# A change to a kernel

A Trainium2 kernel in Tile. Each change is traced through the code before it is run; then its result is given, and at the end why.

## The reference

~~~python
import math
import jax, jax.numpy as jnp
from jax import lax
import numpy as np
D_MODEL = 1024
BATCH = 1
SEQ = 256
DEPTH = 1
N_HEADS = 8
HEAD_DIM = 64
ATTN_WIDTH = N_HEADS * HEAD_DIM
MOBA_BLOCK = 256
MOBA_TOPK = 3
Q_CHUNK = 64
ROPE_THETA = 500000.0
ROT_DIM = HEAD_DIM // 4
CONV_GROUPS = 8
CONV_WIDTH = 512
CONV_K = 3
D_FF = 2816
FFN_CONV_K = 3
GATE_WIDTH = 2 * D_MODEL
IN_WIDTH = 3 * ATTN_WIDTH + 3 * CONV_WIDTH + GATE_WIDTH
DEEPNORM_ALPHA = (2.0 * DEPTH) ** 0.25
DEEPNORM_BETA = (8.0 * DEPTH) ** -0.25
LN_EPS = 1e-5
kernel_name = "hybrid_moba_shortconv_convffn_deepnorm"
def layer_norm(x, g, b):
    xf = x.astype(jnp.float32)
    mu = jnp.mean(xf, axis=-1, keepdims=True)
    var = jnp.mean(jnp.square(xf - mu), axis=-1, keepdims=True)
    y = (xf - mu) * lax.rsqrt(var + LN_EPS) * g.astype(jnp.float32) + b.astype(jnp.float32)
    return y.astype(x.dtype)
def causal_dwconv(x, w):
    k = w.shape[0]
    return lax.conv_general_dilated(
        x, w[:, None, :].astype(x.dtype), window_strides=(1,), padding=[(k - 1, 0)],
        dimension_numbers=("NWC", "WIO", "NWC"), feature_group_count=x.shape[-1])
def rope_tables(positions, dtype):
    inv_freq = ROPE_THETA ** (-jnp.arange(0, ROT_DIM, 2, dtype=jnp.float32) / ROT_DIM)
    ang = positions.astype(jnp.float32)[..., None] * inv_freq
    return jnp.cos(ang)[:, :, None, :].astype(dtype), jnp.sin(ang)[:, :, None, :].astype(dtype)
def apply_partial_rope(x, cos, sin):
    xr, xp = x[..., :ROT_DIM], x[..., ROT_DIM:]
    x1, x2 = xr[..., :ROT_DIM // 2], xr[..., ROT_DIM // 2:]
    rot = jnp.concatenate([x1 * cos - x2 * sin, x2 * cos + x1 * sin], axis=-1)
    return jnp.concatenate([rot, xp], axis=-1)
def moba_attention(q, k, v):
    bsz, s, h, dh = q.shape
    nb = -(-s // MOBA_BLOCK)
    s_pad = nb * MOBA_BLOCK
    pad = ((0, 0), (0, s_pad - s), (0, 0), (0, 0))
    k_blk = jnp.pad(k, pad).reshape(bsz, nb, MOBA_BLOCK, h, dh).transpose(0, 3, 1, 2, 4)
    v_blk = jnp.pad(v, pad).reshape(bsz, nb, MOBA_BLOCK, h, dh).transpose(0, 3, 1, 2, 4)
    k_mean = jnp.mean(k_blk.astype(jnp.float32), axis=3)
    topk = min(MOBA_TOPK, nb)
    scale = 1.0 / math.sqrt(dh)
    nqc = s // Q_CHUNK
    q_c = q.reshape(bsz, nqc, Q_CHUNK, h, dh).transpose(0, 1, 3, 2, 4).reshape(bsz * nqc, h, Q_CHUNK, dh)
    b_idx = jnp.repeat(jnp.arange(bsz, dtype=jnp.int32), nqc)
    c_idx = jnp.tile(jnp.arange(nqc, dtype=jnp.int32), bsz)
    head_ix = jnp.arange(h)[:, None, None]
    blk_ids = jnp.arange(nb, dtype=jnp.int32)
    in_blk = jnp.arange(MOBA_BLOCK, dtype=jnp.int32)
    in_chunk = jnp.arange(Q_CHUNK, dtype=jnp.int32)
    def chunk_body(args):
        qc, b, c = args
        kb, vb, km = k_blk[b], v_blk[b], k_mean[b]
        q_pos = c * Q_CHUNK + in_chunk
        own = (c * Q_CHUNK) // MOBA_BLOCK
        s_blk = jnp.einsum("hqd,hnd->hqn", qc.astype(jnp.float32), km)
        s_blk = jnp.where((blk_ids < own)[None, None, :], s_blk, -jnp.inf)
        _, sel = lax.top_k(s_blk, topk)
        valid = sel < own
        k_sel = kb[head_ix, sel]
        v_sel = vb[head_ix, sel]
        s_sel = jnp.einsum("hqd,hqjtd->hqjt", qc, k_sel, preferred_element_type=jnp.float32) * scale
        s_sel = jnp.where(valid[..., None], s_sel, -jnp.inf).reshape(h, Q_CHUNK, topk * MOBA_BLOCK)
        k_own = lax.dynamic_index_in_dim(kb, own, axis=1, keepdims=False)
        v_own = lax.dynamic_index_in_dim(vb, own, axis=1, keepdims=False)
        s_own = jnp.einsum("hqd,htd->hqt", qc, k_own, preferred_element_type=jnp.float32) * scale
        key_pos = own * MOBA_BLOCK + in_blk
        s_own = jnp.where(key_pos[None, None, :] <= q_pos[None, :, None], s_own, -jnp.inf)
        p = jax.nn.softmax(jnp.concatenate([s_sel, s_own], axis=-1), axis=-1).astype(v.dtype)
        p_sel = p[..., :topk * MOBA_BLOCK].reshape(h, Q_CHUNK, topk, MOBA_BLOCK)
        p_own = p[..., topk * MOBA_BLOCK:]
        return (jnp.einsum("hqjt,hqjtd->hqd", p_sel, v_sel)
                + jnp.einsum("hqt,htd->hqd", p_own, v_own))
    o = lax.map(chunk_body, (q_c, b_idx, c_idx))
    return o.reshape(bsz, nqc, h, Q_CHUNK, dh).transpose(0, 1, 3, 2, 4).reshape(bsz, s, h * dh)
def setup_inputs(seed: int = 0) -> dict:
    key = jax.random.key(seed)
    ks = jax.random.split(key, 16)
    f32 = jnp.float32
    nrm = lambda k, shape, s: jax.random.normal(k, shape, f32) * s
    return {
        "x": jax.random.normal(ks[0], (BATCH, SEQ, D_MODEL), f32),
        "positions": jnp.broadcast_to(jnp.arange(SEQ, dtype=jnp.int32), (BATCH, SEQ)),
        "w_in": nrm(ks[1], (DEPTH, D_MODEL, IN_WIDTH), D_MODEL ** -0.5),
        "b_gate": nrm(ks[2], (DEPTH, GATE_WIDTH), 0.1),
        "w_attn_out": nrm(ks[3], (DEPTH, ATTN_WIDTH, D_MODEL), ATTN_WIDTH ** -0.5),
        "conv_w_mix": nrm(ks[4], (DEPTH, CONV_K, CONV_WIDTH), CONV_K ** -0.5),
        "w_conv_out": nrm(ks[5], (DEPTH, CONV_WIDTH, D_MODEL), CONV_WIDTH ** -0.5),
        "w_o": nrm(ks[6], (DEPTH, D_MODEL, D_MODEL), DEEPNORM_BETA * D_MODEL ** -0.5),
        "ln1_g": 1.0 + nrm(ks[7], (DEPTH, D_MODEL), 0.02),
        "ln1_b": nrm(ks[8], (DEPTH, D_MODEL), 0.02),
        "w_up": nrm(ks[9], (DEPTH, D_MODEL, 2 * D_FF), D_MODEL ** -0.5),
        "conv_w_ffn": nrm(ks[10], (DEPTH, FFN_CONV_K, 2 * D_FF), FFN_CONV_K ** -0.5),
        "w_down": nrm(ks[11], (DEPTH, D_FF, D_MODEL), DEEPNORM_BETA * D_FF ** -0.5),
        "ln2_g": 1.0 + nrm(ks[12], (DEPTH, D_MODEL), 0.02),
        "ln2_b": nrm(ks[13], (DEPTH, D_MODEL), 0.02),
    }
def reference(x, positions, w_in, b_gate, w_attn_out, conv_w_mix, w_conv_out, w_o,
              ln1_g, ln1_b, w_up, conv_w_ffn, w_down, ln2_g, ln2_b):
    bsz, s, _ = x.shape
    cos, sin = rope_tables(positions, x.dtype)
    a = ATTN_WIDTH
    c = CONV_WIDTH
    for l in range(DEPTH):
        proj = x @ w_in[l]
        q = proj[..., 0:a].reshape(bsz, s, N_HEADS, HEAD_DIM)
        k = proj[..., a:2 * a].reshape(bsz, s, N_HEADS, HEAD_DIM)
        v = proj[..., 2 * a:3 * a].reshape(bsz, s, N_HEADS, HEAD_DIM)
        off = 3 * a
        gate_b = proj[..., off:off + c]
        gate_c = proj[..., off + c:off + 2 * c]
        h_in = proj[..., off + 2 * c:off + 3 * c]
        gates = jax.nn.sigmoid(proj[..., off + 3 * c:] + b_gate[l])
        g_att, g_cnv = gates[..., :D_MODEL], gates[..., D_MODEL:]
        q = apply_partial_rope(q, cos, sin)
        k = apply_partial_rope(k, cos, sin)
        y_att = moba_attention(q, k, v) @ w_attn_out[l]
        y_cnv = (gate_b * causal_dwconv(gate_c * h_in, conv_w_mix[l])) @ w_conv_out[l]
        mix = (g_att * y_att + g_cnv * y_cnv) @ w_o[l]
        x = layer_norm(DEEPNORM_ALPHA * x + mix, ln1_g[l], ln1_b[l])
        u = causal_dwconv(x @ w_up[l], conv_w_ffn[l])
        f = (jax.nn.silu(u[..., :D_FF]) * u[..., D_FF:]) @ w_down[l]
        x = layer_norm(DEEPNORM_ALPHA * x + f, ln2_g[l], ln2_b[l])
    return x
_drawn_inputs = setup_inputs
def setup_inputs(seed=0):
    import zlib
    import numpy as np
    out = dict(_drawn_inputs(seed))
    spreads = {}
    factors = {'b_gate': 5.188, 'ln1_g': 2.749, 'ln1_b': 2.867, 'ln2_g': 2.891, 'ln2_b': 2.747}
    for name, (base, spread) in spreads.items():
        noise = np.random.default_rng([zlib.crc32(name.encode()), seed]).standard_normal(out[name].shape)
        drawn = base * np.exp(spread * noise) if base else spread * noise
        out[name] = __import__('jax').numpy.asarray(drawn.astype(out[name].dtype))
    for name, factor in factors.items():
        out[name] = (out[name] * factor).astype(out[name].dtype)
    return out
~~~

## The kernel

This version passes the check below. Parts that the changes do not touch are left out, as marked.

~~~python
import math
from contextlib import ExitStack
import concourse.bass as bass
import concourse.tile as tile
from concourse import mybir
from concourse._compat import with_exitstack
F32 = mybir.dt.float32
F32R = mybir.dt.float32r
BF16 = mybir.dt.bfloat16
I32 = mybir.dt.int32
AF = mybir.ActivationFunctionType
ALU = mybir.AluOpType
P = 128
S = 256
D = 1024
KT = D // P
H = 8
HD = 64
AW = 512
CW = 512
DFF = 2816
NP = DFF // P
ALPHA = 2.0 ** 0.25
EPS = 1e-5
SCALE = 1.0 / math.sqrt(HD)
NEG = -1e30
INV_FREQ = [1.0, 0.1939227432012558, 0.03760603070259094, 0.007292664609849453,
            0.0014142135623842478, 0.00027424818836152554, 5.318295734468848e-05,
            1.0313385246263351e-05]
TWO_PI = 6.283185307179586
PI_LO = 3.1415925
MAGIC = 12582912.0
def two_pi_parts(n, bits):
    parts, rest = [], TWO_PI
    for _ in range(n):
        e = math.floor(math.log2(rest))
        q = 2.0 ** (e - bits + 1)
        c = math.floor(rest / q) * q
        parts.append(c)
        rest -= c
    parts.append(rest)
    return parts
CHUNK = 2048
PIECES = {0: (0, 768, 1280, 1792), 1: (0, 768, 1792)}
OFF_B, OFF_C, OFF_H, OFF_G = 3 * AW, 3 * AW + CW, 3 * AW + 2 * CW, 3 * AW + 3 * CW
TAIL = 8
LAST = 4
def plan():
    chunks, units, first = [], [], {}
    def chunk(*us):
        c, off = len(chunks), 0
        chunks.append([])
        for k, n, blocks in us:
            chunks[c].append(len(units))
            units.append((c, off, k, n, blocks))
            off += k * n
        assert off <= CHUNK
    def mark(name):
        first[name] = len(units)
    def cols(w, c0):
        chunk(*[(8, P, [(w, 0, 8, c0 + u * P, c0 + (u + 1) * P)]) for u in range(2)])
    def rows(w, k):
        chunk(*[(1, D, [(w, k + u, k + u + 1, 0, D)]) for u in range(2)])
# ... lines 64 to 83 left out
    for half in range(2):
        chunk(*[(2, 512, [("w_up", k, k + 1, c, c + 256) for k in (4 * half + 2 * u, 4 * half + 2 * u + 1)
                          for c in (0, DFF)]) for u in range(2)])
    for c in range(1, NP // 2):
        mark(("ug", c))
        cols("w_up", c * 256)
        mark(("uv", c))
        cols("w_up", DFF + c * 256)
        d = c - 1
        if 0 <= 2 * d < NP - TAIL:
            mark(("dn", d))
            rows("w_dn", 2 * d)
    for d in range((NP - TAIL) // 2, NP // 2):
        if ("dn", d) not in first:
            mark(("dn", d))
            rows("w_dn", 2 * d)
    return chunks, units, first
def transfers(chunks, units):
    out, at = [], 0
    for c, us in enumerate(chunks):
        end = units[us[-1]][1] + units[us[-1]][2] * units[us[-1]][3]
        cuts = PIECES.get(c, (0, end))
        assert cuts[-1] == end
        out.append([])
        for a, b in zip(cuts, cuts[1:]):
            out[c].append((a, b, at))
            at += P * (b - a)
    return out
@with_exitstack
def layer_kernel(ctx: ExitStack, tc: tile.TileContext, x, wpack, cpack, ln1_g, ln1_b, ln2_g, ln2_b, out):
    nc = tc.nc
    cst = ctx.enter_context(tc.tile_pool(name="cst", bufs=1))
    big = ctx.enter_context(tc.tile_pool(name="big", bufs=1))
    wp = ctx.enter_context(tc.tile_pool(name="wp", bufs=1))
    tmp = ctx.enter_context(tc.tile_pool(name="tmp", bufs=1))
    psum = ctx.enter_context(tc.tile_pool(name="psum", bufs=4, space=bass.MemoryType.PSUM))
    single = ExitStack()
    ps_pool = single.enter_context(tc.tile_pool(name="ps", bufs=4, space=bass.MemoryType.PSUM))
    ctx.enter_context(tc.manual_schedule())
    def acc_bank(name):
        return psum.tile([P, 512], F32, tag="acc", name=name)
    def ps_bank(name):
        return ps_pool.tile([P, 512], F32, tag="ps", name=name)
    def scratch(shape, name, bufs=None, tag="scr"):
        return tmp.tile(shape, F32, tag=tag, name=name, bufs=bufs or 6)
    xr = big.tile([P, 2, D], F32, tag="x", name="xr")
    RAW_BUFS, HL_BUFS = 3, 9
    chunks, plan_units, U = plan()
    blocks = transfers(chunks, plan_units)
    units = [dict(chunk=c, off=off, shape=(k, n), h=None, l=None) for c, off, k, n, _ in plan_units]
    raws = []
    XR_CHUNK = 20
    def issue_dma(c):
        while len(raws) <= c and len(raws) < len(chunks):
            i = len(raws)
            t = wp.tile([P, CHUNK], F32, tag="raw", name=f"raw{i}", bufs=RAW_BUFS)
            raws.append(t)
            for a, b, off in blocks[i]:
                nc.sync.dma_start(t[:, a:b], wpack[off:off + P * (b - a)].rearrange("(p n) -> p n", p=P))
            if i == XR_CHUNK:
                nc.sync.dma_start(xr, x[0].rearrange("(t p) d -> p t d", p=P))
    LAST_UNITS = [U[("dn", i // 2)] + i % 2 for i in range(NP - LAST, NP)]
    rowsum = cst.tile([P, LAST], F32, name="rowsum")
    unread = []
    def alloc(u, part, tag):
        k, n = units[u]["shape"]
        units[u][part] = wp.tile([P, k, n], F32R, tag=tag, name=f"{tag}{u}", bufs=HL_BUFS)
    def split_start(u):
        issue_dma(units[u]["chunk"] + RAW_BUFS - 1)
        alloc(u, "h", "wh")
        alloc(u, "l", "wl")
    def split_h(u):
        issue_dma(units[u]["chunk"] + RAW_BUFS - 1)
        alloc(u, "h", "wh")
        nc.scalar.activation(units[u]["h"], raw_of(u), AF.Copy)
        if u in LAST_UNITS:
            j = LAST_UNITS.index(u)
            if j == 0:
                unread.append(big.tile([P, LAST, 512], F32, tag="x", name="unread"))
            nc.scalar.activation(unread[0][:, j], raw_of(u)[:, 0, 512:D], AF.Copy, accum_out=rowsum[:, j:j + 1])
    def split_l(u):
        alloc(u, "l", "wl")
        nc.vector.tensor_tensor(units[u]["l"], raw_of(u), units[u]["h"].bitcast(F32), op=ALU.subtract)
    def raw_of(u):
        un = units[u]
        k, n = un["shape"]
        return raws[un["chunk"]][:, un["off"]:un["off"] + k * n].rearrange("p (k n) -> p k n", k=k)
    def split_part(u, k0, k1, eng=None):
        un = units[u]
        hl_split(un["h"][:, k0:k1], un["l"][:, k0:k1], raw_of(u)[:, k0:k1], eng)
    def split(u, eng=None):
        if u < len(units) and units[u]["h"] is None:
            split_start(u)
            split_part(u, 0, units[u]["shape"][0], eng)
        elif u < len(units) and units[u]["l"] is None:
            split_l(u)
    def low(l, src, h):
        nc.vector.tensor_tensor(l, src, h.bitcast(F32), op=ALU.subtract)
    def hl_split(h, l, src, eng=None):
        nc.scalar.activation(h, src, AF.Copy)
        (eng or nc.vector).tensor_tensor(l, src, h.bitcast(F32), op=ALU.subtract)
    ident = cst.tile([P, P], F32, name="ident")
    nc.gpsimd.memset(ident, 0.0)
    nc.gpsimd.affine_select(out=ident, in_=ident, compare_op=ALU.not_equal, fill=1.0, base=0,
                            pattern=[[-1, P]], channel_multiplier=1)
    issue_dma(1)
    warm = ps_bank("warm")
    def warm_up(n):
        some = nc.const_aps.tensor(1.0, (P, P), BF16)
        for i in range(n):
            nc.tensor.matmul(warm[:, 0:P], some, some, start=True, stop=True)
    warm_up(33)
    mask = cst.tile([P, 384], F32, name="mask")
    for c in range(3):
        nc.gpsimd.memset(mask[:, c * P:(c + 1) * P], 0.0)
    nc.gpsimd.affine_select(out=mask[:, 256:384], in_=mask[:, 256:384], compare_op=ALU.is_ge, fill=NEG, base=0,
                            pattern=[[-1, P]], channel_multiplier=1)
    nc.gpsimd.affine_select(out=mask[:, 0:128], in_=mask[:, 0:128], compare_op=ALU.is_ge, fill=NEG, base=0,
                            pattern=[[-1, P]], channel_multiplier=1)
    MASK = [mask[:, 0:128], mask[:, 128:384]]
    PCOL = [slice(0, 128), slice(128, 384)]
    neghalf = cst.tile([P, 1], F32, name="neghalf")
    nc.gpsimd.memset(neghalf, -0.5)
    neghalf2 = cst.tile([P, 1], F32, name="neghalf2")
    ones32 = cst.tile([P, 2], F32, name="ones32")
    nc.gpsimd.memset(ones32, 1.0)
    ones = cst.tile([P, 2], F32R, name="ones")
    invf = cst.tile([P, 8], F32, name="invf")
    for i, f in enumerate(INV_FREQ):
        nc.gpsimd.memset(invf[:, i:i + 1], f)
    consts = cst.tile([P, 162], F32, name="consts")
    nc.sync.dma_start(consts, cpack)
    posi = consts[:, 160:162].bitcast(I32)
    xT = big.tile([P, KT, 2, S], F32R, tag="xT", name="xT")
    xh, xl = xT[:, :, 0], xT[:, :, 1]
    def w_ffn(tap, j):
        return consts[:, tap * 44 + j:tap * 44 + j + 1]
    def bias_gate(j):
        return consts[:, 132 + j:133 + j]
    def w_mix(tap, j):
        return consts[:, 148 + tap * 4 + j:149 + tap * 4 + j]
    cs = cst.tile([P, 2, 2, 8], F32, name="cs")
    RT = {}
    def rope_tables(part):
# ... lines 228 to 231 left out
        if part == 1:
            n, r = RT["n"], RT["r"]
            for c in parts[1:]:
                nc.vector.scalar_tensor_tensor(r, n, -c, r, op0=ALU.mult, op1=ALU.add)
            nc.vector.tensor_scalar(r[:, 0], r[:, 0], math.pi / 2, None, op0=ALU.add)
            nc.vector.tensor_scalar(r, r, PI_LO, -PI_LO, op0=ALU.min, op1=ALU.max)
            return
        posf = cst.tile([P, 2], F32, name="posf")
        nc.vector.tensor_copy(posf, posi)
        ang = cst.tile([P, 2, 8], F32, name="ang")
        nc.vector.tensor_tensor(ang, posf[:, :, None].to_broadcast([P, 2, 8]),
                                invf[:, None, :].to_broadcast([P, 2, 8]), op=ALU.mult)
        n = RT["n"] = cst.tile([P, 2, 2, 8], F32, name="nrev")
        r = RT["r"] = cst.tile([P, 2, 2, 8], F32, name="rrem")
        for f, ph in ((0, 0.25), (1, 0.0)):
            nc.vector.tensor_scalar(n[:, f], ang, 1.0 / TWO_PI, ph, op0=ALU.mult, op1=ALU.add)
        nc.vector.tensor_scalar(n, n, MAGIC, MAGIC, op0=ALU.add, op1=ALU.subtract)
        for f in range(2):
            nc.vector.scalar_tensor_tensor(r[:, f], n[:, f], -parts[0], ang, op0=ALU.mult, op1=ALU.add)
    def mm3(o, ah, al, bh, bl, start, stop):
        nc.tensor.matmul(o, ah, bh, start=start, stop=False)
        nc.tensor.matmul(o, ah, bl, start=False, stop=False)
        nc.tensor.matmul(o, al, bh, start=False, stop=stop)
    def unit_rows(u, k0, banks, ah, al, first, last, ts=(0, 1)):
        un = units[u]
        nk = un["shape"][0]
        for t in ts:
            for k in range(nk):
                mm3(banks[t], ah[:, k0 + k, t * P:(t + 1) * P], al[:, k0 + k, t * P:(t + 1) * P],
                    un["h"][:, k, :], un["l"][:, k, :], first and k == 0, last and k == nk - 1)
    def cols_wide(u, bank, b, n0=0):
        un = units[u]
        for k in range(un["h"].shape[1]):
            nc.tensor.matmul(bank, un["h"][:, k, n0:n0 + P], b[:, k].rearrange("p a s -> p (a s)"), start=k == 0, stop=False)
    def cols_narrow(u, bank, b, n0=0):
        un = units[u]
        nk = un["l"].shape[1]
        for k in range(nk):
            nc.tensor.matmul(bank[:, 0:S], un["l"][:, k, n0:n0 + P], b[:, k, 0], start=False, stop=k == nk - 1)
    def cols_pair(u, second, banks, b):
        cols_wide(u, banks[-1], b)
        if second:
            cols_narrow(u - 1, banks[0], b)
            cols_narrow(u, banks[1], b)
    LA = 4
    qk = big.tile([P, 2, 2, AW], F32, tag="rows", name="qk")
    qkT = big.tile([P, 2, KT, S], F32R, tag="b16", name="qkT")
    vpt = big.tile([P, 3584], F32R, tag="c16", name="vpt")
    vp = vpt[:, 0:2048].rearrange("p (t g n) -> p t g n", t=2, g=4)
    PT = vpt[:, 2048:3584].rearrange("p (a j n) -> p a j n", a=2, j=2)
    aT = big.tile([P, 4, 2, S], F32R, tag="d8", name="aT")
    yT = big.tile([P, 4, 2, S], F32R, tag="e8", name="yT")
    def rope(t):
        xv = qk[:, t].rearrange("p a (h d) -> p (a h) d", d=HD)[:, :, 0:16].rearrange("p h (i f) -> p h i f", i=2)
        a = scratch([P, 16, 2, 8], f"ra{t}")
        b = scratch([P, 16, 2, 8], f"rb{t}")
        co = cs[:, 0, t][:, None, None, :].to_broadcast([P, 16, 2, 8])
        si = cs[:, 1, t][:, None, None, :].to_broadcast([P, 16, 2, 8])
        nc.vector.tensor_tensor(a, xv, co, op=ALU.mult)
        nc.vector.tensor_tensor(b, xv, si, op=ALU.mult)
        nc.vector.tensor_tensor(xv[:, :, 0, :], a[:, :, 0, :], b[:, :, 1, :], op=ALU.subtract)
        nc.vector.tensor_tensor(xv[:, :, 1, :], a[:, :, 1, :], b[:, :, 0, :], op=ALU.add)
    def qk_transpose(g2):
        b = ps_bank(f"qkt{g2}")
        for gi in range(2):
            g = 2 * g2 + gi
            for t in range(2):
                nc.tensor.transpose(b[:, gi * 256 + t * P:gi * 256 + (t + 1) * P],
                                    qk[:, t, g // 4, (g % 4) * P:(g % 4 + 1) * P], ident)
        QB[g2] = b.rearrange("p (g t) -> p g t", g=2)
    QB = {}
    def qk_h(g2):
        nc.scalar.activation(qkT[:, 0, 2 * g2:2 * g2 + 2, :], QB[g2], AF.Copy)
    def qk_l(g2):
        low(qkT[:, 1, 2 * g2:2 * g2 + 2, :], QB[g2], qkT[:, 0, 2 * g2:2 * g2 + 2, :])
    SB, SM, PR = {}, {}, {}
    def scores(ps):
        for p in ps:
            SB[p] = [ps_bank(f"s{p}_{j}") for j in range(2)]
        for t in range(2):
            n = (t + 1) * P
            for p in ps:
                for a, b in ((0, slice(0, 2)), (1, 0)) if t == 0 else ((0, 0), (0, 1), (1, 0)):
                    for j in range(2):
                        hs = slice(j * HD, (j + 1) * HD)
                        o = SB[p][j][:, t * 256:t * 256 + n]
                        if t == 0 and a == 0:
# ... lines 319 to 321 left out
    def masks_low(p):
        SM["lo", p] = scratch([P, 2, P], f"lo{p}", tag="fc", bufs=4)
        for j in range(2):
            nc.scalar.activation(SM["lo", p][:, j], SB[p][j][:, 128:256], AF.Copy)
        nc.gpsimd.tensor_tensor(SM["lo", p], SM["lo", p], MASK[0][:, None, :].to_broadcast([P, 2, P]), op=ALU.add)
    def masked(p):
        st = tmp.tile([P, 16], F32, tag="st", name=f"st{p}", bufs=4)
        if p == 2:
            SM["late"] = big.tile([P, 2, 2, 384], F32, tag="rows", name="sm23")
        sm = scratch([P, 2, 384], f"sm{p}", tag="pr", bufs=2) if p < 2 else SM["late"][:, p - 2]
        for t in (1, 0):
            for j in range(2):
                nc.vector.tensor_tensor_reduce(
                    out=sm[:, j, PCOL[t]], in0=SB[p][j][:, t * 256:t * 256 + P * (t + 1)],
                    in1=MASK[1] if t else SM["lo", p][:, j], scale=SCALE,
                    scalar=-3.0e38, op0=ALU.add, op1=ALU.max, accum_out=st[:, 2 * t + j:2 * t + j + 1])
        nc.vector.tensor_scalar(st[:, 4:8], st[:, 0:4], -1.0, None, op0=ALU.mult)
        SM[p] = (sm, st)
    def exps(p):
        sm, st = SM[p]
        for t in range(2):
            for j in range(2):
                i = 2 * t + j
                nc.scalar.activation(sm[:, j, PCOL[t]], sm[:, j, PCOL[t]], AF.Exp, bias=st[:, 4 + i:5 + i],
                                     accum_out=st[:, 8 + i:9 + i])
        PR[p] = (sm, st)
    def normalize(p):
        pr, st = PR[p]
        nc.vector.reciprocal(st[:, 12:16], st[:, 8:12])
        for t in range(2):
            for j in range(2):
                i = 2 * t + j
                nc.vector.tensor_scalar(pr[:, j, PCOL[t]], pr[:, j, PCOL[t]], st[:, 12 + i:13 + i], None, op0=ALU.mult)
    def probs_T(p):
        pr = PR[p][0]
        for j in range(2):
            b = ps_bank(f"ptp{p}_{j}")
            nc.tensor.transpose(b[:, 0:128], pr[:, j, 256:384], ident)
            nc.tensor.transpose(b[:, 128:256], pr[:, j, 0:128], ident)
            nc.tensor.transpose(b[:, 256:384], pr[:, j, 128:256], ident)
            PR[p, j] = b
    def probs_h(p, j):
        nc.scalar.activation(PT[:, 0, j], PR[p, j][:, 0:384], AF.Copy)
    def probs_l(p, j):
        low(PT[:, 1, j], PR[p, j][:, 0:384], PT[:, 0, j])
    def attend(p):
        PR[p, "o"] = [ps_bank(f"av{p}_{j}") for j in range(2)]
        for j in range(2):
            b = PR[p, "o"][j]
            js = slice(j * P, (j + 1) * P)
            nc.tensor.matmul(b, vp[:, 0, p, js], PT[:, :, j, 128:384], start=True, stop=False)
            nc.tensor.matmul(b.rearrange("p (a q) -> p a q", a=2)[:, :, 128:256], vp[:, 1, p, js], PT[:, :, j, 0:128],
                             start=False, stop=True)
    def attend_out(p):
        c = PR[p, "c"] = scratch([P, 2, S], f"ac{p}")
        for j in range(2):
            b, hs, ls = PR[p, "o"][j], slice(j * HD, (j + 1) * HD), slice((1 - j) * HD, (2 - j) * HD)
            nc.scalar.activation(c[hs, 0], b[hs, S:2 * S], AF.Copy)
            nc.scalar.activation(c[hs, 1], b[ls, 0:S], AF.Copy)
        nc.gpsimd.tensor_tensor(c[:, 0], c[:, 0], c[:, 1], op=ALU.add)
    def attend_sum(p):
        c = PR[p, "c"]
        for j in range(2):
            hs = slice(j * HD, (j + 1) * HD)
            nc.vector.tensor_tensor(c[hs, 0], PR[p, "o"][j][hs, 0:S], c[hs, 0], op=ALU.add)
    def attend_h(p):
        nc.scalar.activation(aT[:, p, 0, :], PR[p, "c"][:, 0], AF.Copy)
    def attend_l(p):
        low(aT[:, p, 1, :], PR[p, "c"][:, 0], aT[:, p, 0, :])
    beside = {}
    def at(u, part, f, *a):
        beside.setdefault(u, {}).setdefault(part, []).append((f, a))
    def at_once(u, part, f, *a):
        beside.setdefault(u, {}).setdefault(part, []).insert(0, (f, a))
    done = {"h": 0, "l": 0}
    SPLIT_LAST = U["up0"]
    def slot(u, products=None):
        if products:
            products()
        mine = beside.pop(u, {})
        for f, a in mine.get("pe", []) + mine.get("act", []):
            f(*a)
        while done["h"] <= min(u + LA + 1, SPLIT_LAST):
            if units[done["h"]]["h"] is None:
                split_h(done["h"])
            done["h"] += 1
        for f, a in mine.get("first", []):
            f(*a)
        while done["l"] <= min(u + LA, SPLIT_LAST):
            if units[done["l"]]["l"] is None:
                split_l(done["l"])
            done["l"] += 1
        for f, a in mine.get("dve", []):
            f(*a)
    def evac_rows(i, banks):
        for t in range(2):
            nc.scalar.activation(qk[:, t, i, :], banks[t], AF.Copy)
    def evac_v(banks):
        for t in range(2):
            b = banks[t].rearrange("p (g j d) -> p g j d", g=4, j=2)
            o = vp[:, t].rearrange("p g (a d) -> p g a d", d=HD)
            hl_split(o[:, :, 0:4:3], o[:, :, 1:3], b)
# ... lines 424 to 446 left out
    def x_split(k):
        issue_dma(k + RAW_BUFS - 1)
        hl_split(xh[:, k, :], xl[:, k, :], raws[k][:, 0:S])
    def qkv_split(k):
        if k < KT:
            x_split(k)
            u = U["qkv"] + 3 * k + 1
            if k < 3:
                split_start(u)
                split_part(u, 0, 1)
                split_part(u, 1, 2)
            split(u)
            split(u + 1)
    def qkv_weights(k, m):
        ua, ub = (units[U["qkv"] + 3 * k + 1 + e] for e in range(2))
        return (ub["h"][:, 0, :], ub["l"][:, 0, :]) if m == 2 else (ua["h"][:, m, :], ua["l"][:, m, :])
    banks = [[acc_bank(f"{m}{t}") for t in range(2)] for m in "qk"] + [[ps_bank(f"v{t}") for t in range(2)]]
    def qkv_passes(k, m, ts, ps):
        wh, wl = qkv_weights(k, m)
        for t in ts:
            for p in ps:
                nc.tensor.matmul(banks[m][t], (xl if p == 2 else xh)[:, k, t * P:(t + 1) * P], wl if p == 1 else wh,
                                 start=k == 0 and p == 0, stop=k == KT - 1 and p == 2)
# ... lines 470 to 499 left out
    CB = {}
    def conv_sum_act(nm, pr, e):
        if e == 0:
            CB["s", nm, pr] = scratch([P, 2, S], f"c{nm}{pr}")
        nc.scalar.activation(CB["s", nm, pr][:, e], CB[nm, pr][e][:, S:2 * S], AF.Copy)
    def conv_sum_dve(nm, pr, e):
        s = CB["s", nm, pr][:, e]
        nc.vector.tensor_tensor(s, CB[nm, pr][e][:, 0:S], s, op=ALU.add)
    def conv1(pr):
        z = scratch([P, 2, S + 2], f"z{pr}", tag="z", bufs=1)
        nc.vector.memset(z[:, :, 0:2], 0.0)
        nc.vector.tensor_tensor(z[:, :, 2:S + 2], CB["s", "c", pr], CB["s", "h", pr], op=ALU.mult)
        CB["z", pr] = z
    def conv2_act(pr, e):
        if e == 0:
            CB["t", pr] = scratch([P, 2, S], f"ct{pr}")
        nc.scalar.activation(CB["t", pr][:, e], CB["z", pr][:, e, 2:S + 2], AF.Copy, scale=w_mix(2, 2 * pr + e))
    def conv2_dve(pr, e):
        z, t = CB["z", pr], CB["t", pr]
        for tap in (1, 0):
            nc.vector.scalar_tensor_tensor(t[:, e], z[:, e, tap:S + tap], w_mix(tap, 2 * pr + e), t[:, e],
                                           op0=ALU.mult, op1=ALU.add)
    def conv3(pr):
        t = CB["t", pr]
        nc.vector.tensor_tensor(t, CB["s", "b", pr], t, op=ALU.mult)
    def conv4_act(pr):
        nc.scalar.activation(yT[:, 2 * pr:2 * pr + 2, 0, :], CB["t", pr], AF.Copy)
    def conv4_dve(pr):
        low(yT[:, 2 * pr:2 * pr + 2, 1, :], CB["t", pr], yT[:, 2 * pr:2 * pr + 2, 0, :])
# ... lines 529 to 540 left out
    GB = {}
    gates = None
    def gate_sum_act(j):
        g = GB["s", j] = scratch([P, S], f"gs{j}", tag="gs", bufs=3)
        nc.scalar.activation(g, GB[j][:, S:2 * S], AF.Copy)
    def gate_sum_dve(j):
        g = GB["s", j]
        nc.vector.tensor_tensor(g, GB.pop(j)[:, 0:S], g, op=ALU.add)
    def gate(j):
        nc.scalar.activation(gates[:, j % 8, j // 8, :], GB.pop(("s", j)), AF.Sigmoid, bias=bias_gate(j))
# ... lines 551 to 555 left out
    def two_units(u, names):
        banks = []
        for e in range(2):
            banks.append(acc_bank(names[e]))
            slot(u + e, lambda: cols_pair(u + e, e == 1, banks, xT))
        return banks
# ... lines 562 to 564 left out
    for j in range(0, 16, 2):
        if j == 2:
            gates = big.tile([P, 8, 2, S], F32, tag="b16", name="gates")
        GB[j], GB[j + 1] = two_units(U[("g", 0)] + j, [f"g{j + e}" for e in range(2)])
    mT = big.tile([P, 2, KT, S], F32R, tag="c16", name="mT")
    single.close()
    pairs = ctx.enter_context(tc.tile_pool(name="pairs", bufs=2, space=bass.MemoryType.PSUM))
    def ps_pair(name):
        return pairs.tile([P, 2, 512], F32, tag="pair", name=name)
    M = {}
    def mix_act(i):
        t = M["t", i] = scratch([P, 2, S], f"m{i}")
        nc.scalar.activation(t, M[i][:, :, S:2 * S], AF.Copy)
    def mix_sum(i):
        t = M["t", i]
        nc.vector.tensor_tensor(t, M.pop(i)[:, :, 0:S], t, op=ALU.add)
    def mix_dve(i):
        t = M["t", i]
        nc.vector.tensor_tensor(t, gates[:, i], t, op=ALU.mult)
        nc.gpsimd.tensor_tensor(t[:, 0], t[:, 0], t[:, 1], op=ALU.add)
    def mix_h(i):
        nc.scalar.activation(mT[:, 0, i, :], M["t", i][:, 0], AF.Copy)
    def mix_l(i):
        low(mT[:, 1, i, :], M.pop(("t", i))[:, 0], mT[:, 0, i, :])
    Y0 = U[("ao", 0)]
    def mixed(i):
        M[i] = ps_pair(f"y{i}")
        half, e, n0 = i // 4, i // 2 % 2, i % 2 * P
        parts = [(U[("co", half)] + e, M[i][:, 1], yT, n0), (U[("ao", half)] + e, M[i][:, 0], aT, n0)]
        if i == 0:
            for part in parts:
                cols_wide(*part)
                cols_narrow(*part)
        else:
            for f in (cols_wide, cols_narrow):
                for part in parts:
                    f(*part)
    for i in range(8):
        at(Y0 + i + 1, "act", mix_act, i)
        at(Y0 + i + 1, "first" if i else "dve", mix_sum, i)
        at(Y0 + i + 1, "dve", mix_dve, i)
    for i in range(8):
# ... lines 607 to 610 left out
    ln1 = big.tile([P, 2, D], F32, tag="d8", name="ln1")
    for i, g in enumerate((ln1_g, ln1_b)):
        nc.gpsimd.dma_start(ln1[:, i, :], bass.AP(tensor=g.tensor, offset=g.offset, ap=[[0, P], [1, D]]))
    def norm_stats(r, stats, pieces):
        mv = tmp.tile([P, 4], F32, tag="mv", name="mv", bufs=4)
        nc.vector.bn_aggr(mv[:, 0:2], stats[:, 0:pieces, :])
        nc.gpsimd.tensor_tensor(mv[:, 3:4], mv[:, 1:2], neghalf, op=ALU.pow)
        return mv
    def norm_apply(o, r, mv, g, b):
        nc.vector.scalar_tensor_tensor(o, r, mv[:, 0:1], g, op0=ALU.subtract, op1=ALU.mult)
        nc.vector.scalar_tensor_tensor(o, o, mv[:, 3:4], b, op0=ALU.mult, op1=ALU.add)
    x1 = big.tile([P, 2, D], F32, tag="rows", name="x1")
    x1T = big.tile([P, KT, 2, S], F32R, tag="xT", name="x1T")
    def with_eps(stats):
        nc.vector.tensor_scalar(stats[:, 0, 2:3], stats[:, 0, 2:3], EPS * D, None, op0=ALU.add)
    def residual(t, nh, bank, res, r, stats, piece, c0, c1):
        nc.vector.scalar_tensor_tensor(r[:, c0:c1], res[:, t, c0:c1], ALPHA, bank[:, c0 - nh * 512:c1 - nh * 512],
                                       op0=ALU.mult, op1=ALU.add)
        nc.vector.bn_stats(stats[:, piece, :], r[:, c0:c1])
        if piece == 0:
            with_eps(stats)
    def norm1(t, r, stats):
        mv = norm_stats(r, stats, 2)
        for c in range(2):
            cc = slice(c * 512, (c + 1) * 512)
            norm_apply(x1[:, t, cc], r[:, cc], mv, ln1[:, 0, cc], ln1[:, 1, cc])
    def wo_rows(k, t, banks, nhs=(0, 1)):
        un = units[U["wo"] + k]
        for nh in nhs:
            mm3(banks[nh], mT[:, 0, k, t * P:(t + 1) * P], mT[:, 1, k, t * P:(t + 1) * P],
                un["h"][:, 0, nh * 512:(nh + 1) * 512], un["l"][:, 0, nh * 512:(nh + 1) * 512], k == 0, k == 7)
    r1 = [xr[:, t] for t in range(2)]
    st1 = [tmp.tile([P, 4, 6], F32, tag="stats", name=f"stats{t}", bufs=2) for t in range(2)]
    banks = [acc_bank(f"o0{nh}") for nh in range(2)]
    for k in range(8):
        slot(U["wo"] + k, lambda: wo_rows(k, 0, banks))
    for nh in range(2):
        residual(0, nh, banks[nh], xr, r1[0], st1[0], nh, nh * 512, nh * 512 + 512)
    norm1(0, r1[0], st1[0])
    nc.scalar.activation(neghalf2, neghalf, AF.Silu)
    nc.scalar.activation(ones, ones32, AF.Copy)
    banks = [acc_bank(f"o1{nh}") for nh in range(2)]
    for k in range(4):
        wo_rows(k, 1, banks)
# ... lines 655 to 658 left out
    def x1_transpose(t, cs=(0, 1)):
        for c in cs:
            b = acc_bank(f"x1t{t}{c}")
            for j in range(4):
                nc.tensor.transpose(b[:, j * P:(j + 1) * P], x1[:, t, (4 * c + j) * P:(4 * c + j + 1) * P], ident)
            hl_split(x1T[:, 4 * c:4 * c + 4, 0, t * P:(t + 1) * P], x1T[:, 4 * c:4 * c + 4, 1, t * P:(t + 1) * P],
                     b.rearrange("p (j t) -> p j t", j=4))
    ln2 = big.tile([P, 2, D], F32, tag="e8", name="ln2")
    for i, g in enumerate((ln2_g, ln2_b)):
        nc.gpsimd.dma_start(ln2[:, i, :], bass.AP(tensor=g.tensor, offset=g.offset, ap=[[0, P], [1, D]]))
    FT = {}
    PB = {}
    def f_tile(i):
        g = i // 8
        if g not in FT:
            FT[g] = big.tile([P, 8, 2, S], F32R, tag=("b16", "c16", "b16")[g], name=f"f{g}")
        return FT[g][:, i % 8]
    def ffn0_act(i):
        PB["b", i] = scratch([P, 2, S], f"fb{i}")
        nc.scalar.activation(PB["b", i], PB[i][:, :, S:2 * S], AF.Copy)
    def ffn0_dve(i):
        both = PB.pop(("b", i))
        nc.vector.tensor_tensor(both, PB[i][:, :, 0:S], both, op=ALU.add)
        PB[i] = both.rearrange("p a t -> p (a t)")
    def ffn1_act(i):
        PB["c", i] = [scratch([P, S], f"fc{i}_{a}", tag="fc", bufs=4) for a in range(2)]
        for a, j in ((0, i), (1, NP + i)):
            nc.scalar.activation(PB["c", i][a], PB[i][:, a * S:(a + 1) * S], AF.Copy, scale=w_ffn(2, j))
    def ffn1_dve(i):
        pb = PB[i]
        for a, j in ((0, i), (1, NP + i)):
            c = PB["c", i][a]
            nc.vector.scalar_tensor_tensor(c[:, 1:S], pb[:, a * S:a * S + S - 1], w_ffn(1, j), c[:, 1:S],
                                           op0=ALU.mult, op1=ALU.add)
            nc.vector.scalar_tensor_tensor(c[:, 2:S], pb[:, a * S:a * S + S - 2], w_ffn(0, j), c[:, 2:S],
                                           op0=ALU.mult, op1=ALU.add)
    def ffn2_act(i):
        PB["s", i] = scratch([P, S], f"fs{i}")
        nc.scalar.activation(PB["s", i], PB["c", i][0], AF.Silu)
    def ffn2_dve(i):
        PB["f", i] = scratch([P, S], f"ff{i}")
        nc.vector.tensor_tensor(PB["f", i], PB.pop(("s", i)), PB.pop(("c", i))[1], op=ALU.mult)
    def ffn3_act(i):
        nc.scalar.activation(f_tile(i)[:, 0, :], PB["f", i], AF.Copy)
    def ffn3_dve(i):
        ft = f_tile(i)
        nc.vector.tensor_tensor(ft[:, 1, :], PB.pop(("f", i)), ft[:, 0, :].bitcast(F32), op=ALU.subtract)
    FFN = ((ffn0_act, ffn0_dve), (ffn1_act, ffn1_dve), (ffn2_act, ffn2_dve), (ffn3_act, ffn3_dve))
# ... lines 707 to 714 left out
    def up0_rows(t):
        bank = acc_bank("up0_1") if t else ps_pair("up0_0")[:, 0]
        for c in range(4):
            if t == 0 and c == 3:
                x1_transpose(1, (0,))
            unit_rows(u0 + c, 2 * c, {t: bank}, x1T[:, :, 0], x1T[:, :, 1], c == 0, c == 3, ts=(t,))
        rr = scratch([P, 512], f"up0r_{t}")
        rows[t] = rr
        return bank, rr
    b0, r0 = up0_rows(0)
    x1_transpose(1, (1,))
    nc.scalar.activation(r0, b0, AF.Copy)
    for v in range(4, 8):
        split(u0 + v)
    b1, r1 = up0_rows(1)
    nc.scalar.activation(r1, b1, AF.Copy)
    for i in range(2):
        PB[i] = acc_bank(f"pb{i}")
    def up0_T(i):
        for a in range(2):
            for t in range(2):
                nc.tensor.transpose(PB[i][:, a * S + t * P:a * S + (t + 1) * P],
                                    rows[t][:, a * 256 + i * P:a * 256 + (i + 1) * P], ident)
    dacc = [[acc_bank(f"d{t}{nh}") for nh in range(2)] for t in range(2)]
    def down(i, ts=(0, 1), nhs=(0, 1)):
        un = units[U[("dn", i // 2)] + i % 2]
        ft = f_tile(i)
        for t in ts:
            for nh in nhs:
                mm3(dacc[t][nh], ft[:, 0, t * P:(t + 1) * P], ft[:, 1, t * P:(t + 1) * P],
                    un["h"][:, 0, nh * 512:(nh + 1) * 512], un["l"][:, 0, nh * 512:(nh + 1) * 512],
                    i == 0, i == (NP - 1 if t == 0 else NP - LAST - 1 if nh else NP - TAIL - 1))
    def down_on(i, bank, c0, c1):
        un = units[U[("dn", i // 2)] + i % 2]
        ft = f_tile(i)
        for a, w in ((0, "h"), (0, "l"), (1, "h")):
            nc.tensor.matmul(bank, ft[:, a, P:2 * P], un[w][:, 0, c0:c1], start=False, stop=a == 1 and i == NP - 1,
                             skip_group_check=True)
    pending = []
    def take(n):
        out = []
        for stage, i in list(pending):
            if len(out) < n and i not in [p for _, p in out]:
                out.append((stage, i))
                pending.remove((stage, i))
        return out
    seq = []
    for c in range(1, NP // 2):
        for e in range(2):
            i = 2 * c + e
            seq.append(("g", i, U[("ug", c)] + e))
            seq.append(("v", i, U[("uv", c)] + e))
            d = i - 3
            if 0 <= d < NP - TAIL:
                seq.append(("d", d, U[("dn", d // 2)] + d % 2))
    for d in range(NP - TAIL, NP):
        seq.append(("t", d, U[("dn", d // 2)] + d % 2))
    done = {"h": u0 + 8 - seq[0][2], "l": u0 + 8 - seq[0][2]}
    def slot(k, stages):
        for st, i in stages:
            FFN[st][0](i)
        la = LA if k < 20 else LA + 1
        while done["h"] < min(len(seq), k + la + 2):
            split_h(seq[done["h"]][2])
            done["h"] += 1
        while done["l"] < min(len(seq), k + la + 1):
            split_l(seq[done["l"]][2])
            done["l"] += 1
        for st, i in stages:
            FFN[st][1](i)
    tail_from = next(k for k, s in enumerate(seq) if s[0] == "t")
    for k, (kind, i, u) in enumerate(seq[:tail_from]):
        if kind == "g":
            pair, first_unit = ps_pair(f"pb{i}"), u
            cols_wide(u, pair[:, 0], x1T)
        elif kind == "v":
            cols_wide(u, pair[:, 1], x1T)
            cols_narrow(first_unit, pair[:, 0], x1T)
            cols_narrow(u, pair[:, 1], x1T)
            PB[i] = pair
        else:
            down(i)
        if k == 0:
            up0_T(0)
            up0_T(1)
            pending.extend([(st, p) for p in range(2) for st in (1, 2, 3)])
        stages = take(2 if k > 11 or len(pending) > 6 else 1)
        if kind == "v":
            stages.insert(0, (0, i))
            pending.extend([(st, i) for st in (1, 2, 3)])
        slot(k, stages)
    for k in range(TAIL):
        down(NP - TAIL + k, (0,))
        slot(tail_from + k, take(2))
    assert not pending
    sums = tmp.tile([P, 8], F32, tag="sums", name="sums", bufs=1)
    def seed(c, o, bank, cc):
        nc.vector.scalar_tensor_tensor(o, x1[:, 1, cc], ALPHA, bank, op0=ALU.mult, op1=ALU.add,
                                       accum_out=sums[:, c:c + 1] if c else None)
    cols3 = (slice(0, 512), slice(512, 768), slice(768, D))
    seed(0, dacc[1][0], dacc[1][0], cols3[0])
    for i in range(NP - TAIL, NP - LAST):
        down(i, (1,), (1,))
    pairs = [ps_pair(f"e{c}") for c in range(2)]
    tail_banks = (dacc[1][0], *(pair[:, 0, 0:256] for pair in pairs))
    fs = big.tile([P, LAST, 2, P], F32, tag="d8", name="fs")
    for j in range(LAST):
        nc.scalar.activation(fs[:, j], f_tile(NP - LAST + j)[:, :, P:2 * P].bitcast(F32), AF.Copy, scale=rowsum[:, j:j + 1])
    def fs_add(a, b):
        nc.gpsimd.tensor_tensor(a, a, b, op=ALU.add)
    for j in range(2):
        fs_add(fs[:, j], fs[:, j + 2])
    fs_add(fs[:, 0], fs[:, 1])
    fs_add(fs[:, 0, 0], fs[:, 0, 1])
    fsr = big.tile([P, 2, P], F32R, tag="xT", name="fsr")
    r0 = x1[:, 0]
    stats = tmp.tile([P, 4, 6], F32, tag="stats", name="rstats", bufs=2)
    for nh in range(2):
        residual(0, nh, dacc[0][nh], x1, r0, stats, nh, nh * 512, nh * 512 + 512)
    mv = norm_stats(r0, stats, 2)
    for c in (1, 2):
        seed(c, tail_banks[c], dacc[1][1][:, 256 * c - 256:256 * c], cols3[c])
    hl_split(fsr[:, 0], fsr[:, 1], fs[:, 0, 0])
    nc.vector.tensor_tensor(sums[:, 3:4], sums[:, 1:2], sums[:, 2:3], op=ALU.add)
    for c in range(2):
        cc = slice(c * 512, (c + 1) * 512)
        norm_apply(r0[:, cc], r0[:, cc], mv, ln2[:, 0, cc], ln2[:, 1, cc])
        nc.sync.dma_start(out[0, 0:P, cc], r0[:, cc])
    mean = acc_bank("mean")
    for i in range(NP - TAIL, NP):
        down_on(i, tail_banks[0], 0, 512)
        if i == NP - 2:
            for part_hl in range(2):
                nc.tensor.matmul(mean[:, 0:2], fsr[:, part_hl], ones, start=part_hl == 0, stop=part_hl == 1)
    for c in (1, 2):
        for i in range(NP - LAST, NP):
            down_on(i, tail_banks[c], cols3[c].start, cols3[c].stop)
    nc.vector.tensor_scalar(sums[:, 5:6], mean[:, 0:1], sums[:, 3:4], -1.0 / D, op0=ALU.add, op1=ALU.mult)
    res = wp.tile([P, CHUNK], F32, tag="raw", name="res", bufs=RAW_BUFS)
    stats = tmp.tile([P, 4, 6], F32, tag="stats", name="rstats1", bufs=2)
    mv = tmp.tile([P, 4], F32, tag="mv", name="mv", bufs=4)
    def scaled(c):
        nc.vector.scalar_tensor_tensor(res[:, cols3[c]], tail_banks[c], sums[:, 4:5], ln2[:, 0, cols3[c]],
                                       op0=ALU.add, op1=ALU.mult)
    for piece, bank in enumerate((tail_banks[0][:, 0:256], tail_banks[0][:, 256:512], *tail_banks[1:])):
        nc.vector.bn_stats(stats[:, piece, :], bank)
        if piece == 1:
            nc.vector.bn_aggr(mv[:, 0:2], stats[:, 0:2, :])
            nc.vector.tensor_scalar(sums[:, 4:5], mv[:, 0:1], -512.0 / D, sums[:, 5:6], op0=ALU.mult, op1=ALU.add)
            with_eps(stats)
        if piece in (1, 2):
            scaled(piece - 1)
    nc.vector.bn_aggr(mv[:, 0:2], stats)
    nc.gpsimd.tensor_tensor(mv[:, 3:4], mv[:, 1:2], neghalf, op=ALU.pow)
    scaled(2)
    for cc, queue in ((slice(0, 640), nc.sync), (slice(640, D), nc.scalar)):
        nc.vector.scalar_tensor_tensor(res[:, cc], res[:, cc], mv[:, 3:4], ln2[:, 1, cc], op0=ALU.mult, op1=ALU.add)
        queue.dma_start(out[0, P:2 * P, cc], res[:, cc])
_INS = ['x', 'ln1_g', 'ln1_b', 'ln2_g', 'ln2_b']
def packed(inputs):
    import numpy as np
    f = {k: np.asarray(v) for k, v in inputs.items()}
    mats = dict(xT=f["x"][0].T, w_in=f["w_in"][0], ao=f["w_attn_out"][0], co=f["w_conv_out"][0], w_o=f["w_o"][0],
                w_up=f["w_up"][0], w_dn=f["w_down"][0])
    chunks, units, _ = plan()
    rows = np.zeros((len(chunks), P, CHUNK), np.float32)
    for c, off, k, n, blocks in units:
        for w, k0, k1, c0, c1 in blocks:
            m = (k1 - k0) * (c1 - c0)
            rows[c, :, off:off + m] = mats[w][k0 * P:k1 * P, c0:c1].reshape(k1 - k0, P, c1 - c0).transpose(1, 0, 2).reshape(P, m)
            off += m
    wpack = np.concatenate([rows[c, :, a:b].ravel() for c, cuts in enumerate(transfers(chunks, units)) for a, b, _ in cuts])
    cpack = np.concatenate([f["conv_w_ffn"][0].reshape(3, 2 * NP, P).transpose(2, 0, 1).reshape(P, 6 * NP),
                            f["b_gate"][0].reshape(16, P).T,
                            f["conv_w_mix"][0].reshape(3, 4, P).transpose(2, 0, 1).reshape(P, 12),
                            f["positions"][0].astype(np.int32).reshape(2, P).T.copy().view(np.float32)], axis=1)
    return dict(wpack=wpack, cpack=np.ascontiguousarray(cpack))
def kernel(**inputs):
    import numpy as np
    import concourse.bacc as bacc
    from concourse.bass_utils import run_bass_kernel_spmd
    nc = bacc.Bacc("TRN2", target_bir_lowering=False, num_devices=1)
    arrays, aps = {}, {}
    for name, a in {**{n: np.ascontiguousarray(inputs[n]) for n in _INS}, **packed(inputs)}.items():
        arrays[f"in_{name}"] = a
        aps[name] = nc.dram_tensor(f"in_{name}", a.shape, mybir.dt.from_np(a.dtype), kind="ExternalInput").ap()
    o = nc.dram_tensor("out_0", (1, S, D), F32, kind="ExternalOutput").ap()
# ... lines 902 to 906 left out
~~~

## The check

Each version is built for the chip and then run in the instruction-level simulator with its race detector on. The run must end, and the outputs must be finite and agree with the reference within bounds. A version can fail by a data race, a semaphore race, a deadlock, NaN or inf, wrong values, a read of memory that it has not written, or a refusal by the build. The simulator fills memory that was never written with NaN and refuses most reads of bytes that still belong to an earlier tile. Tile gives a tile its slot at its first write; tiles of one tag take their slots in the order in which the code first writes them, while other ready work may be reordered; a deadlock over slots is found when the kernel is built. The race detector takes semaphore waits and drains, with what follows from them, as order. Queue order serves between TensorE's matmuls and transposes, except in the row-tile case below; on another engine it does not order a compute instruction's write after an earlier compute instruction's read, whatever the distance. It also counts as data races, when nothing orders them, two engines on one PSUM bank and 32-partition quadrant, reads included; two matmuls from different row tiles of one tiling mode into one bank and quadrant; and two Pool instructions in which different Q7 cores both read or both write the same 16 partitions, the cores being counted from each operand's start partition. A wait on an engine's compute instruction covers its earlier compute instructions. Most reads of SBUF or PSUM bytes last written under another tensor's name are refused, padding included.

## Change 1, to the kernel above

~~~diff
--- before.py
+++ after.py
@@ -854,7 +854,7 @@
     stats = tmp.tile([P, 4, 6], F32, tag="stats", name="rstats1", bufs=2)
     mv = tmp.tile([P, 4], F32, tag="mv", name="mv", bufs=4)
     def scaled(c):
-        nc.vector.scalar_tensor_tensor(res[:, cols3[c]], tail_banks[c], sums[:, 4:5], ln2[:, 0, cols3[c]],
+        nc.vector.scalar_tensor_tensor(tail_banks[c], tail_banks[c], sums[:, 4:5], ln2[:, 0, cols3[c]],
                                        op0=ALU.add, op1=ALU.mult)
     for piece, bank in enumerate((tail_banks[0][:, 0:256], tail_banks[0][:, 256:512], *tail_banks[1:])):
         nc.vector.bn_stats(stats[:, piece, :], bank)
@@ -865,11 +865,16 @@
         if piece in (1, 2):
             scaled(piece - 1)
     nc.vector.bn_aggr(mv[:, 0:2], stats)
-    nc.gpsimd.tensor_tensor(mv[:, 3:4], mv[:, 1:2], neghalf, op=ALU.pow)
+    rstd = mv[:, 3:4]
+    nc.gpsimd.tensor_tensor(rstd, mv[:, 1:2], neghalf, op=ALU.pow)
     scaled(2)
-    for cc, queue in ((slice(0, 640), nc.sync), (slice(640, D), nc.scalar)):
-        nc.vector.scalar_tensor_tensor(res[:, cc], res[:, cc], mv[:, 3:4], ln2[:, 1, cc], op0=ALU.mult, op1=ALU.add)
-        queue.dma_start(out[0, P:2 * P, cc], res[:, cc])
+    between = res[:, cols3[1]]
+    nc.scalar.activation(between, tail_banks[1], AF.Copy, scale=rstd)
+    nc.gpsimd.tensor_tensor(between, between, ln2[:, 1, cols3[1]], op=ALU.add)
+    for c, queue in ((0, nc.sync), (2, nc.scalar)):
+        nc.vector.scalar_tensor_tensor(res[:, cols3[c]], tail_banks[c], rstd, ln2[:, 1, cols3[c]], op0=ALU.mult, op1=ALU.add)
+        queue.dma_start(out[0, P:2 * P, cols3[c]], res[:, cols3[c]])
+    nc.sync.dma_start(out[0, P:2 * P, cols3[1]], between)
 _INS = ['x', 'ln1_g', 'ln1_b', 'ln2_g', 'ln2_b']
 def packed(inputs):
     import numpy as np
~~~

### Trace

1. The hunks, in order.
   - Hunk 1: `scaled(c)` changes its output from `res[:, cols3[c]]` (SBUF, tag "raw") to `tail_banks[c]`, so it becomes in place in PSUM. The banks are `dacc[1][0]` (tag "acc"), and half of the first bank of each of pairs `e0` and `e1` (tag "pair").
   - Hunk 2a: `rstd` names `mv[:, 3:4]`; the Pool `pow` is unchanged.
   - Hunk 2b: `between = res[:, cols3[1]]` is columns 512 to 768. ScalarE writes it from `tail_banks[1]` with `scale=rstd`, and Pool adds `ln2[:, 1, 512:768]` in place.
   - Hunk 2c: the loop over halves 0:640 and 640:1024 becomes a loop over `cols3[0]` and `cols3[2]`, reading PSUM and writing `res`, with DMAs on sync and scalar.
   - Hunk 2d: a third output DMA on sync carries `between`.

2. Shapes and columns. `cols3` is 0:512, 512:768, 768:1024. `tail_banks[0]` is [128, 512]; `tail_banks[1]` and `[2]` are `pair[:, 0, 0:256]`, so [128, 256]. The DMAs write `out[0, 128:256]` at 0:512, 768:1024 and 512:768. Together that is 1024 columns with no overlap, so no output byte is missed or written twice.

3. Does `scaled` now destroy data that the statistics still need? By hand:
   - piece 0: `bn_stats` on `tail_banks[0][:, 0:256]`, no `scaled`.
   - piece 1: `bn_stats` on `tail_banks[0][:, 256:512]`, then `bn_aggr`, `sums[:, 4:5]`, `with_eps`, and `scaled(0)`, which overwrites all 512 columns. Both readers come earlier.
   - piece 2: `bn_stats` on `tail_banks[1]`, then `scaled(1)`.
   - piece 3: `bn_stats` on `tail_banks[2]`, no `scaled`.
   - After the loop: `bn_aggr(mv[:, 0:2], stats)`, `pow`, `scaled(2)`.
   
   Each bank's statistics are taken before its overwrite in code order, so the values fed to `bn_aggr` match the old version.

4. Is that write after read enforced, since all of it runs on VectorE and queue order does not count? For `scaled(0)`, `bn_aggr(mv[:, 0:2], stats[:, 0:2, :])` needs both `bn_stats` results, and `scaled(0)` needs `sums[:, 4:5]`, derived from that `mv`; the data chain orders it. For `scaled(2)`, the final `bn_aggr` reads all four pieces and so waits on piece 3. Only `scaled(1)` directly follows its reader: `bn_stats(stats[:, 2, :], tail_banks[1])`, then a write of `tail_banks[1]`. Its scalar `sums[:, 4:5]` is older, so no data chain covers it. The dependence is on one tile, `e0`, with overlapping ranges; Tile records write-after-read from each tile's access history and emits the wait where the engine has not observed the required tick. That wait closes it, and this is the pair on which the verdict leans most.

5. Is the in-place form legal? `in0` and the output are fp32 PSUM; the scalar `sums[:, 4:5]` and `in1` (`ln2`) are SBUF. The Trainium skill's PSUM page permits VectorE 4-byte writes and at most one tensor input from PSUM; there is exactly one. Each element is read and written at its own address. `seed(0, dacc[1][0], dacc[1][0], ...)` already has the same in-place pattern, and the page supports it independently.

6. Could TensorE still be writing these banks? `down_on` for `tail_banks[0]` ends with `i == NP - 1`, 21, and `stop` set; `bn_stats` pieces 0 and 1 wait for it. While `scaled(0)` writes that bank, TensorE may still be in `e0` and `e1`, which are other banks. `scaled(1)` comes after piece 2, which waits for all of `e0`'s matmuls. `e1` is finished likewise by piece 3. `e0` and `e1` are separate two-bank tiles, so `scaled(1)` on `e0` beside matmuls on `e1` touches different banks. No matmul accumulates into these regions afterwards, so the written-bits do not matter.

7. Does the longer life of `dacc[1][0]` disturb slots? The "acc" tag has 4 slots. `mean` is the last "acc" tile printed, first written before any `scaled`, while `dacc[1][0]` is live in both versions; it can take a bank of `dacc[0]`, whose `residual` readers come earlier in the code. No "pair" tile follows `e1`. Extra readers at the end delay nobody.

8. `res` gets its "raw" slot at its first write, which moves from `scaled(0)` to the ScalarE `activation`. It remains the last tile of that tag; earlier holders' readers are `split_h` on ScalarE and `split_l` on VectorE, all before. Every read of `res`, by Pool and by the DMAs, covers exactly columns just written under that name: 512:768 by ScalarE, 0:512 and 768:1024 by VectorE. Columns 1024 to 2048 stay unwritten but unread.

9. The ScalarE step. `AF.Copy` with a [128, 1] `scale` is the form `conv2_act` uses, and the ScalarE page gives func(scale * in + bias) with pointer scale. It reads `tail_banks[1]` after `scaled(1)`, a read after write on `e0` across engines, and `rstd` after Pool's `pow`. Meanwhile VectorE can be in `scaled(2)` on `e1`, or in the final multiply-add on `dacc[1][0]` or `e1`. None of these is in `e0`'s bank, so no collision pairs VectorE with ScalarE.

10. The Pool step. `between` and `ln2[:, 1, 512:768]` are both SBUF fp32, [128, 256], starting at partition 0. Neighbours on Pool are `pow`, also from partition 0, so each core stays on its own 16 partitions. `between` is written by ScalarE first, a cross-engine dependence that Tile waits on. `ln2` was filled by its `dma_start` long before and nothing rewrites it.

11. Can the engines block each other? `pow` (Pool) needs `bn_aggr`. `activation` (ScalarE) needs `pow` and `scaled(1)`. The add (Pool) needs `activation`. VectorE's two final ops need `rstd` and `scaled`, nothing from ScalarE or the later add. ScalarE's DMA needs VectorE's c = 2 op. Sync sends c = 0, then `between` after Pool. The graph is acyclic, and all producers stand earlier in code.

12. Values. Old: `((bank + s) * g) * rstd + b`. New for columns 0:512 and 768:1024: the same operations with the intermediate kept as fp32 in PSUM. For 512:768: `rstd * scaled`, then `+ b`, the same formula rounded in fp32. `rstd` is column 3 of the current `mv`, written by `pow` from variance plus eps as before. The difference is rounding only.

13. Weighing. Columns, values, slots, banks and the dependency graph all close. The riskiest new access is `scaled(1)` writing `tail_banks[1]` straight after VectorE's `bn_stats` read it; it rests on Tile turning the recorded write-after-read on `e0` into a wait. If that wait were missing, nothing would order the two. The forecast is that the version passes.

Verdict before the run: it passes the check (chance of passing: 80 in 100).

### Result

The version passed the check. It also gave the right result on a Trainium2 chip.

## Why change 1 passed

A near version gave wrong values:

~~~text
output 0 (1, 256, 1024): relative error 5.489e-01 (under 2e-2 is asked for); farthest at (0, 188, 367): 3.1482551097869873 for 14.050528526306152
~~~

From that version to this one (the hunks that bear on the fault; 3 others are left out):

~~~diff
--- before.py
+++ after.py
@@ -832,43 +833,47 @@
         residual(0, nh, dacc[0][nh], x1, r0, stats, nh, nh * 512, nh * 512 + 512)
     mv = norm_stats(r0, stats, 2)
-    seed(0, tail_banks[0], dacc[1][0], cols3[0])
-    norm_apply(r0[:, 0:512], r0[:, 0:512], mv, ln2[:, 0, 0:512], ln2[:, 1, 0:512])
-    nc.sync.dma_start(out[0, 0:P, 0:512], r0[:, 0:512])
     for c in (1, 2):
         seed(c, tail_banks[c], dacc[1][1][:, 256 * c - 256:256 * c], cols3[c])
     hl_split(fsr[:, 0], fsr[:, 1], fs[:, 0, 0])
-    nc.vector.scalar_tensor_tensor(sums[:, 3:4], sums[:, 0:1], sums[:, 1:2], sums[:, 2:3], op0=ALU.add, op1=ALU.add)
-    norm_apply(r0[:, 512:D], r0[:, 512:D], mv, ln2[:, 0, 512:D], ln2[:, 1, 512:D])
-    nc.sync.dma_start(out[0, 0:P, 512:D], r0[:, 512:D])
-    twice_g = unread[0][:, 0]
-    nc.scalar.activation(twice_g, ln2[:, 0], AF.Copy, scale=2.0)
-    nc.scalar.activation(neghalf2, ones32[:, 0:1], AF.Sqrt)
+    nc.vector.tensor_tensor(sums[:, 3:4], sums[:, 1:2], sums[:, 2:3], op=ALU.add)
+    for c in range(2):
+        cc = slice(c * 512, (c + 1) * 512)
+        norm_apply(r0[:, cc], r0[:, cc], mv, ln2[:, 0, cc], ln2[:, 1, cc])
+        nc.sync.dma_start(out[0, 0:P, cc], r0[:, cc])
     mean = acc_bank("mean")
-    for i in range(NP - LAST, NP):
+    for i in range(NP - TAIL, NP):
         down_on(i, tail_banks[0], 0, 512)
         if i == NP - 2:
             for part_hl in range(2):
                 nc.tensor.matmul(mean[:, 0:2], fsr[:, part_hl], ones, start=part_hl == 0, stop=part_hl == 1)
-    for c, f in ((4, -1.0 / D), (5, -1.0 / (32 * D))):
-        nc.vector.tensor_scalar(sums[:, c:c + 1], mean[:, 0:1], sums[:, 3:4], f, op0=ALU.add, op1=ALU.mult)
     for c in (1, 2):
         for i in range(NP - LAST, NP):
             down_on(i, tail_banks[c], cols3[c].start, cols3[c].stop)
+    nc.vector.tensor_scalar(sums[:, 5:6], mean[:, 0:1], sums[:, 3:4], -1.0 / D, op0=ALU.add, op1=ALU.mult)
     res = wp.tile([P, CHUNK], F32, tag="raw", name="res", bufs=RAW_BUFS)
-    square = scratch([P, 512], "square")
-    for c, cc in enumerate(cols3):
-        nc.scalar.activation(square[:, 0:cc.stop - cc.start], tail_banks[c], AF.Square, bias=sums[:, 5:6],
-                             scale=1.0 / 32, accum_out=sums[:, 6 + c:7 + c])
-        nc.vector.scalar_tensor_tensor(res[:, cc], tail_banks[c], sums[:, 4:5], twice_g[:, cc], op0=ALU.add, op1=ALU.mult)
-        if c == 1:
-            nc.vector.tensor_scalar(sums[:, 9:10], sums[:, 6:7], sums[:, 7:8], EPS, op0=ALU.add, op1=ALU.add)
-    y = sums[:, 10:11]
-    nc.scalar.activation(y, sums[:, 8:9], AF.Sqrt, bias=sums[:, 9:10])
-    nc.vector.tensor_tensor(sums[:, 11:12], sums[:, 8:9], sums[:, 9:10], op=ALU.add)
-    nc.vector.scalar_tensor_tensor(sums[:, 12:13], y, y, sums[:, 11:12], op0=ALU.mult, op1=ALU.add)
-    nc.vector.reciprocal(sums[:, 13:14], sums[:, 12:13])
-    for cc, queue in ((slice(0, 640), nc.sync), (slice(640, D), nc.scalar)):
-        nc.vector.scalar_tensor_tensor(res[:, cc], res[:, cc], sums[:, 13:14], ln2[:, 1, cc], op0=ALU.mult, op1=ALU.add)
-        queue.dma_start(out[0, P:2 * P, cc], res[:, cc])
+    stats = tmp.tile([P, 4, 6], F32, tag="stats", name="rstats1", bufs=2)
+    mv = tmp.tile([P, 4], F32, tag="mv", name="mv", bufs=4)
+    def scaled(c):
+        nc.vector.scalar_tensor_tensor(tail_banks[c], tail_banks[c], sums[:, 4:5], ln2[:, 0, cols3[c]],
+                                       op0=ALU.add, op1=ALU.mult)
+    for piece, bank in enumerate((tail_banks[0][:, 0:256], tail_banks[0][:, 256:512], *tail_banks[1:])):
+        nc.vector.bn_stats(stats[:, piece, :], bank)
+        if piece == 1:
+            nc.vector.bn_aggr(mv[:, 0:2], stats[:, 0:2, :])
+            nc.vector.tensor_scalar(sums[:, 4:5], mv[:, 0:1], -512.0 / D, sums[:, 5:6], op0=ALU.mult, op1=ALU.add)
+            with_eps(stats)
+        if piece in (1, 2):
+            scaled(piece - 1)
+    nc.vector.bn_aggr(mv[:, 0:2], stats)
+    rstd = mv[:, 3:4]
+    nc.gpsimd.tensor_tensor(rstd, mv[:, 1:2], neghalf, op=ALU.pow)
+    scaled(2)
+    between = res[:, cols3[1]]
+    nc.scalar.activation(between, tail_banks[1], AF.Copy, scale=rstd)
+    nc.gpsimd.tensor_tensor(between, between, ln2[:, 1, cols3[1]], op=ALU.add)
+    for c, queue in ((0, nc.sync), (2, nc.scalar)):
+        nc.vector.scalar_tensor_tensor(res[:, cols3[c]], tail_banks[c], rstd, ln2[:, 1, cols3[c]], op0=ALU.mult, op1=ALU.add)
+        queue.dma_start(out[0, P:2 * P, cols3[c]], res[:, cols3[c]])
+    nc.sync.dma_start(out[0, P:2 * P, cols3[1]], between)
 _INS = ['x', 'ln1_g', 'ln1_b', 'ln2_g', 'ln2_b']
 def packed(inputs):
~~~

The normalisation scale is where it could most easily have broken. The passing version takes `nc.gpsimd.tensor_tensor(rstd, mv[:, 1:2], neghalf, op=ALU.pow)`: variance with EPS (added by `with_eps`) to the power -0.5. Both the ScalarE `scale=rstd` and the final VectorE line, run for `c` 0 and 2, multiply by it.

The near version refined a square root instead. With v the variance plus EPS, `y` is about sqrt(v), `sums[:, 12:13]` is y*y + v, and `sums[:, 13:14]` is its reciprocal. With `twice_g` the result is 2g(x - mean)/(y*y + v). The refined inverse root is 2y/(y*y + v), so a factor `y` is missing and the rows are divided by v, not sqrt(v).

The message agrees. The farthest point, row 188, lies in the second 128 rows, the only ones that path wrote. Its ratio, 14.05/3.148, is about 4.46. Ignoring the bias, and taking that one ratio for every row of the second half, shrinking half the rows by 4.46 gives sqrt(0.5)*(1 - 1/4.46), about 0.549, against the reported 5.489e-01. Repairing only the factor was not run.

The in-place PSUM write is also safe: each `bn_stats` precedes its `scaled`, and the write is fp32 with one PSUM tensor input, as the Trainium skill's PSUM page requires. The deciding rule, the algebra of the inverse root, comes from the code.

The trace in hindsight. Step 12 decided the values: `rstd` is column 3 of the current `mv`, from `pow`, and only rounding changes. Steps 3 and 4 decided the new in-place write, statistics first and then the overwrite. Step 4's doubt, `scaled(1)` right after `bn_stats` on the same half bank, rested on Tile turning the recorded dependence into a wait. Recounted: `cols3` gives 512 + 256 + 256 = 1024 columns, and the last `down_on` index is 21. The slot doubts of steps 7 and 8 are settled, since the kernel built and ran.

To carry over. When a change rewrites a layer norm's tail, write out the whole scale that reaches the output and check that it equals (variance + eps)^-0.5, every factor of a Newton form included. When a result is then kept in place in PSUM, check that each bank's statistics are read before its overwrite.
